# A change to a kernel

A Trainium2 kernel in raw Bass. Each change is traced through the code before it is run; then its result is given, and at the end why.

## The inputs

From the reference program:

~~~python
D_MODEL = 1024
BATCH = 1
SEQ = 512
DEPTH = 2
GRID_W = 64
CTX_LEN = 256
EPS = 1e-6
ROPE_BASE = 10000.0
HEAD_DIM = 64
SWA_HEADS = 6
SWA_KV_HEADS = 2
SWA_WINDOW = 128
SWA_BLOCK = 128
GDN_HEADS = 6
GDN_DK = 64
GDN_DV = 64
GDN_CONV = 5
GDN_CHUNK = 64
MLA_HEADS = 4
MLA_Q_RANK = 192
MLA_KV_RANK = 128
MLA_NOPE = 64
MLA_ROPE = 32
MLA_V = 64
MLA_BLOCK = 128
D_MIX = SWA_HEADS * HEAD_DIM + GDN_HEADS * GDN_DV + MLA_HEADS * MLA_V
GDN_QKV = 2 * GDN_HEADS * GDN_DK + GDN_HEADS * GDN_DV
PROJ_SPLITS = (SWA_HEADS * HEAD_DIM, SWA_KV_HEADS * HEAD_DIM, SWA_KV_HEADS * HEAD_DIM,
               GDN_QKV, GDN_HEADS * GDN_DV, 4 * GDN_HEADS,
               MLA_Q_RANK, MLA_KV_RANK, MLA_ROPE)
D_PROJ = sum(PROJ_SPLITS)
N_EXPERTS = 64
MOE_TOP_K = 8
MOE_GROUPS = 8
MOE_TOPK_GROUPS = 4
D_EXPERT = 256
D_SHARED = 256
ROUTED_SCALE = 2.5
MOE_BLOCK = 128
kernel_name = "hybrid_dit_hymba_swa_gdn_mla_moe"
~~~

The reference program's inputs, by name, type and shape:

~~~text
x: float32 [1, 512, 1024]
c: float32 [1, 1024]
ctx: float32 [1, 256, 1024]
c_ctx: float32 [1024]
ada_w: float32 [2, 1024, 6144]
ada_b: float32 [2, 6144]
mix_norm_pre: float32 [2, 1024]
mix_norm_post: float32 [2, 1024]
ffn_norm_pre: float32 [2, 1024]
ffn_norm_post: float32 [2, 1024]
w_in: float32 [2, 1024, 2552]
w_out: float32 [2, 1024, 1024]
swa_sink: float32 [2, 6]
gdn_conv_w: float32 [2, 5, 1152]
gdn_a_log: float32 [2, 2, 6]
gdn_dt_bias: float32 [2, 2, 6]
gdn_norm_w: float32 [2, 64]
mla_q_norm: float32 [2, 192]
mla_w_uq: float32 [2, 192, 384]
mla_kv_norm: float32 [2, 128]
mla_w_ukv: float32 [2, 128, 512]
router_w: float32 [2, 1024, 64]
router_bias: float32 [2, 64]
expert_w_gate: float32 [2, 64, 1024, 256]
expert_w_up: float32 [2, 64, 1024, 256]
expert_w_down: float32 [2, 64, 256, 1024]
shared_w_gate: float32 [2, 1024, 256]
shared_w_up: float32 [2, 1024, 256]
shared_w_down: float32 [2, 256, 1024]
~~~

## The kernel

This version passes the check below. Parts that the changes do not touch are left out, as marked.

~~~python
import numpy as np
import concourse.bass as bass
from concourse import mybir
from contextlib import ExitStack
F32 = mybir.dt.float32
I32 = mybir.dt.int32
ACT = mybir.ActivationFunctionType
ALU = mybir.AluOpType
AX = mybir.AxisListType
P = 128
D = 1024
DK = D // P
NLAYER = 2
SEQ, CTXN = 512, 256
NLT, NT = SEQ // P, (SEQ + CTXN) // P
NTOK = NT * P
EPS = 1e-6
GRID_W = 64
SWA_H, SWA_KV, HD = 6, 2, 64
GH = 6
MH, MNOPE, MROPE = 4, 64, 32
# ... lines 22 to 27 left out
W_VB = SWA_KV * HD + 4 * GH
# ... lines 29 to 31 left out
GCH = 3 * GH * HD
# ... lines 33 to 39 left out
NE, TOPK, DE = 64, 8, 256
# ... lines 41 to 45 left out
QUAD = 32
QUADS = P // QUAD
# ... lines 48 to 51 left out
def n_units(nq):
    return n_blocks(nq) // HALVES
def shape_constants():
    parts, at = {}, {}
# ... lines 56 to 76 left out
    def rope(dim):
# ... lines 78 to 82 left out
        for k, pos in enumerate((t // GRID_W, t % GRID_W)):
            ang = (pos.astype(np.float32)[:, None] * inv[None, :]).astype(np.float32).astype(np.float64)
            for s in range(2):
                c = k * half + s * n
                cos[:SEQ, c:c + n] = np.cos(ang)
                sin[:SEQ, c:c + n] = np.sin(ang) * (-1 if s == 0 else 1)
        lay = lambda a: a.reshape(NT, P, dim).transpose(1, 0, 2).reshape(P, NT * dim)
        return np.concatenate([lay(cos), lay(sin)], 1)
# ... lines 91 to 97 stand in the diff
    for k, v in parts.items():
        at[k] = (n, n + v.shape[1])
        n += v.shape[1]
    return np.ascontiguousarray(np.concatenate([np.asarray(v, np.float64) for v in parts.values()], 1)
# ... lines 102 to 130 left out
        self.tensor, self.words, self.used = tensor, words, []
# ... lines 132 to 154 left out
ARENA_WORDS = 53208
WRING = 5
LOW = 3
WSLOT = DK * 2 * DE + 2 * D
def plan_at(nq):
    n, m = n_blocks(nq) + 2 * HALVES, n_units(nq) + 2
    return n, n + m, n + m + NE + 1
def build(nc, A, out):
    C_AT = shape_constants()[1]
    S_AT, NSMALL = small_layout()
    NCONST = max(b for _, b in C_AT.values())
    dram = lambda name, shape, dt=F32: nc.dram_tensor(name, shape, dt).ap()
    xres = dram("xres", (NTOK, D))
    h2_dram = dram("h2", (NTOK, D))
# ... lines 169 to 176 stand in the diff
        sbuf = arena.take
        psum = outer.enter_context(nc.psum_tensor("psum", [P, 8, 512], F32))
        const = sbuf(outer, "const", [P, NCONST])
# ... lines 180 to 184 left out
        def cst(name, a=0, b=None):
            lo, hi = C_AT[name]
            return const[:, lo + a:(lo + b if b is not None else hi)]
# ... lines 188 to 208 left out
        SHIFT = 64
        ROOMS = (NT * GCH + 6 * NTOK, (4 + 2 * MH) * NTOK + NT * MH * HD)
        def phase_modulation(xt, x_in):
            NB = 4
            st, S = ExitStack(), Sems(nc, "mod")
            with st:
# ... lines 215 to 220 left out
                w_in = [S(f"w_in{r}") for r in range(NB)]
# ... lines 222 to 308 left out
                                last = nc.tensor.matmul(psum[:, 2 * (n % 2) + c, :], cst("ones"),
                                                        diag[:, n % 2, c * 512:(c + 1) * 512], start=True, stop=True)
# ... lines 311 to 318 left out
        def carve(block):
            at = [0]
            def piece(*shape):
                n = int(np.prod(shape))
                assert at[0] + n <= block.shape[1]
                ap = block[:, at[0]:at[0] + n]
                at[0] += n
                if len(shape) > 1:
                    names = [f"d{k}" for k in range(len(shape))]
                    ap = ap.rearrange(f"p ({' '.join(names)}) -> p {' '.join(names)}", **dict(zip(names[1:], shape[1:])))
                return ap
            return piece
        def front_rows(featroom, l):
            first = carve(featroom)
            return first(2 if l else NT, D), first(D), first(2, D)
# ... lines 334 to 340 stand in the diff
                assert units <= at and at + DK * 384 <= units + 6 * NTOK
                self.wt = arena.tensor[0:P, at:at + DK * 384]
                self.sems = Sems(nc, "next")
                self.x_out, self.w_in = self.sems("x_out"), self.sems("w_in")
        def phase_front(l, nq, vb, featroom, lateroom, X, x_in, nxt):
# ... lines 346 to 362 left out
            with st:
# ... lines 364 to 378 left out
                mh = sbuf(st, "mh", [P, 12])
# ... lines 380 to 386 left out
                w_in, up_in = [nxt.w_in if l and r == 0 else S(f"w_in{r}") for r in range(3)], S("up_in")
                const_in = S("const_in")
# ... lines 389 to 396 stand in the diff
                    S("fsq_done"), S("fss_done"), S("rn_done"), S("unit_done"), S("u_turned"), S("u_out"))
# ... lines 398 to 404 left out
                with nc.Block() as block:
                    @block.sync
                    def _(sp):
                        def load_chan(c):
                            sp.dma_start(wt[:, WOFF[c]:WOFF[c] + DK * 384].rearrange("p (k n) -> p k n", n=384),
                                         A["w_gdn"][l][:, :, c * 384:(c + 1) * 384]).then_inc(w_in[c], 16)
                        def load_tok(c):
                            sp.wait_ge(prod, 6 * (c + 1))
                            a, w = sum(TOKC[:c]), TOKC[c]
                            sp.dma_start(wt[:, WOFF[c]:WOFF[c] + DK * w].rearrange("p (k n) -> p k n", n=w),
                                         A["w_tok"][l][:, :, a:a + w]).then_inc(w_in[c], 16)
                        if l:
                            sp.wait_ge(nxt.x_out, 16 * NT)
# ... lines 418 to 421 left out
                        if l == 0:
                            sp.dma_start(const[:, P:], A["const"][:, P:]).then_inc(const_in, 16)
# ... lines 424 to 434 stand in the diff
                            sp.wait_ge(z_ready, i + 1)
# ... lines 436 to 443 stand in the diff
                        pool.wait_ge(set_up, 1)
                        for i in range(normed, NT):
                            pool.wait_ge(ms_done, i - normed + 1)
                            nc.gpsimd.tensor_tensor(hss[:, i:i + 1], hss[:, i:i + 1], mh[:, 0:1], ALU.pow).then_inc(rstd, 1)
                        for a, b in ((0, PAD), (PAD + SEQ, CTX0), (CW - PAD, CW)):
                            nc.gpsimd.memset(chan[:, :, a:b], 0.0).then_inc(set_up, 1)
                        for i in range(NT):
                            pool.wait_ge(fss_done, i + 1)
                            nc.gpsimd.tensor_tensor(nrm[:, i], nrm[:, i], mh[:, :], ALU.pow).then_inc(rn_done, 1)
                        for i in range(NT):
                            pool.wait_ge(cms_done, i + 1)
                            nc.gpsimd.tensor_tensor(ss[:, i], ss[:, i], mh[:, 0:2], ALU.pow).then_inc(rs_done, 1)
# ... lines 456 to 806 left out
        def phase_attention(l, nq, vb, sqT, skT, mqT, mkT, mv, cat):
# ... lines 808 to 818 left out
            NU = len(units)
# ... lines 820 to 994 left out
        def phase_gdn_prepare(l, vb, feat, gqT, gkT, U, WT, QT, IT, KO, gS):
# ... lines 996 to 1000 left out
            with st:
                X = sbuf(st, "Xl", [P, 4, GW])
# ... lines 1003 to 1282 left out
        def phase_gdn_scan(l, nq, U, WT, QT, IT, KO, gS, ob, wo, ct, sz, w_in, c_in):
# ... lines 1284 to 1293 left out
            with st:
# ... lines 1295 to 1303 left out
                with nc.Block() as block:
# ... lines 1305 to 1390 left out
                    def _(act):
                        for t in range(NSTEP):
# ... lines 1393 to 1397 left out
                            for d in range(2):
                                i, r = orders[d][t] // 2, orders[d][t] % 2
                                dst = late[half(r), (t + 1) % 2] if second_visit(t) else ob[half(r), i]
                                nc.scalar.copy(hq(dst), psum[half(r), 2 + 2 * d:4 + 2 * d, :].rearrange("p q (m n) -> p q m n", n=P)[:, :, 0:3, 0:HD]).then_inc(o_copied, 1)
                S.end()
        def token_weights(ch, i, wk, route_keep):
            sel, wn, d8, big = route_keep
            V = nc.vector
            ch(V.tensor_tensor(big[:, :, :], sel[:, i].unsqueeze(1).to_broadcast([P, 8, NE]),
                               d8[:, i].unsqueeze(2).to_broadcast([P, 8, NE]), ALU.is_equal))
            ch(V.tensor_tensor(big[:, :, :], big[:, :, :], wn[:, i].unsqueeze(1).to_broadcast([P, 8, NE]), ALU.mult))
            ch(V.tensor_reduce(wk[:, i], big[:, :, :], AX.X, ALU.add))
# ... lines 1410 to 1416 stand in the diff
            NB, NU = n_blocks(nq), n_units(nq)
            NUC, NBC = NU + 2, NB + 2 * HALVES
            T_LATE, T_FREE, T_END = plan_at(nq)
            wo, rows, cT, ct = merge_room(W)
# ... lines 1421 to 1424 left out
            with st:
# ... lines 1426 to 1439 left out
                mh = sbuf(st, "mh4", [P, GH])
# ... lines 1441 to 1454 left out
                di = sbuf(st, "di", [P, nq, 8], I32)
# ... lines 1456 to 1461 left out
                sel, wn, d8, big = route_keep
                yb = hh
                po = xT.rearrange("p r (k n) -> p r k n", k=TOPK)
                bo = [ap[:, 0:TOPK * NU].rearrange("p (k n) -> p k n", n=NU) for ap in (xt[2], tt)]
                SLOTS = {s: (2 * (s - 3), 2 * (s - 3) + 1) for s in range(3, 3 + nq // 2)}
# ... lines 1467 to 1474 left out
                turned_c, hT_ready, lg_prod, score_done, step, mh_set = (
# ... lines 1476 to 1478 left out
                m_ready, pos_done, ends_ready, pos_taken, col_done, cmp_ready, be_done, same_ready, hot_ready, hot_used, idx_done = (
                    S("m_ready"), S("pos_done"), S("ends_ready"), S("pos_taken"), S("col_done"), S("cmp_ready"), S("be_done"),
# ... lines 1481 to 1486 stand in the diff
                    @block.sync
                    def _(sp):
# ... lines 1489 to 1499 left out
                        sp.dma_start(wr[:, :, :], A["router"][l]).then_inc(wr_in, 16)
                        for i in range(2, nq):
                            load(i)
                            if i == 2:
                                sp.dma_start(w_gu[:, :, :], A["w_gu"][l * (NE + 1)]).then_inc(ws_in, 16)
# ... lines 1505 to 1524 left out
                        sp.wait_ge(gathered[0], 16 * QUADS)
# ... lines 1526 to 1532 left out
                    def _(pool):
                        nc.gpsimd.memset(mh[:, :], -0.5).then_inc(mh_set, 1)
                        pool.wait_ge(mh_set, 1)
                        def power(wait, r, sem, i):
                            pool.wait_ge(wait, i + 1)
                            nc.gpsimd.tensor_tensor(r[:, i], r[:, i], mh[:, 0:r.shape[2]], ALU.pow).then_inc(sem, 1)
                        power(ms1, r1, p1, 0)
                        power(ms1, r1, p1, 1)
                        for i in range(nq):
                            if i + 2 < nq:
# ... lines 1543 to 1549 stand in the diff
                            nc.gpsimd.tensor_tensor(hid[:, t % 2], sg[:, t % 2], su_[:, t % 2], ALU.mult).then_inc(hid_ready, 1)
                        for r in range(2):
                            pool.wait_ge(h_out[r], 16 * len(range(r, nq, 2)))
# ... lines 1553 to 1560 stand in the diff
                        def square_head(i):
                            if i >= 2:
                                act.wait_ge(ms1, i - 1)
                            nc.scalar.activation(sq[:, i % 2], ob[:, i], ACT.Square).then_inc(gate_done, 1)
                        def take_cat(i):
# ... lines 1566 to 1568 left out
                            nc.scalar.copy(two(cT[:, i % 2]), psum[:, 0:2, :]).then_inc(cT_ready, 1)
# ... lines 1570 to 1574 left out
                        def square_x(i):
                            act.wait_ge(x_ready, i + 1)
                            act.dma_start(xres[i * P:(i + 1) * P, :], xt[i % 3]).then_inc(x_out[i % 3], 16)
# ... lines 1578 to 1585 left out
                        def gate_shared(t):
# ... lines 1587 to 1590 left out
                            nc.scalar.copy(su_[:, t % 2], psum[:, 2 + t % 2, DE:2 * DE]).then_inc(up_done, 1)
                        def take_hidden(t):
# ... lines 1593 to 1595 left out
                            nc.scalar.copy(hTe[:, t % 2], psum[:, 7, 0:DE]).then_inc(hTe_ready, 1)
                        def take_shared(t):
# ... lines 1598 to 1601 left out
                            else:
# ... lines 1603 to 1612 stand in the diff
                            nc.scalar.copy(two(rows[:, j, s]), psum[:, 4 + 2 * (n % 2):6 + 2 * (n % 2), :]).then_inc(row_copied, 1)
# ... lines 1614 to 1636 left out
                        take_hidden(0)
# ... lines 1638 to 1645 stand in the diff
                    @block.tensor
                    def _(pe):
# ... lines 1648 to 1655 left out
                        def project(i):
                            if i == 0:
                                pe.wait_ge(w_in, 16)
# ... lines 1659 to 1703 left out
                        def shared_out(t):
# ... lines 1705 to 1714 left out
                                last = nc.tensor.matmul(psum[:, 0, i * NE:(i + 1) * NE], cst("before") if j == i else cst("ones"), M[:, j],
                                                        start=(j == 0), stop=(j == i))
# ... lines 1717 to 1725 left out
                                nc.tensor.matmul(psum[:, 1, 0:NE], cst("ones"), M[:, j], start=(j == 0), stop=(j == nq - 1))
# ... lines 1727 to 1729 left out
                            nc.tensor.matmul(psum[0:NE, 1, 0:1], ends[0:1, :], cst("ones")[0:1, 0:1], start=True, stop=True).then_inc(col_done, 1)
                        def block_experts():
                            pe.wait_ge(cmp_ready, -(-NB // P))
                            nc.tensor.matmul(psum[0:1, 1, 0:NB], cst("ones")[0:NE, 0:1], cmpb[:, :], start=True, stop=True).then_inc(be_done, 1)
# ... lines 1734 to 1753 left out
                                last = nc.tensor.matmul(psum[:, 4 + 2 * (n % 2) + c, :], cst("ones"), hh[:, n % 2, c * 512:(c + 1) * 512],
                                                        start=True, stop=True)
# ... lines 1756 to 1794 left out
                    def _(dve):
# ... lines 1796 to 1899 left out
                        V.tensor_tensor(sel[:, :, :], pos, tmpe[:, :].unsqueeze(1).to_broadcast([P, nq, NE]), ALU.add).then_inc(pos_taken, 1)
                        dve.wait_ge(pos_taken, 1)
                        ch(V.tensor_tensor(sel[:, :, :], sel[:, :, :], M[:, :, :], ALU.mult))
                        for i in range(nq):
# ... lines 1904 to 1910 stand in the diff
                        ch(V.tensor_copy(b8[:, :, :], di[:, :, :]))
# ... lines 1912 to 1920 left out
                        for i in range(nq):
# ... lines 1922 to 1925 left out
                            V.tensor_tensor(bo[i % 2], cst("iota", 0, NU).unsqueeze(1).to_broadcast([P, TOPK, NU]),
                                            b8[:, i].unsqueeze(2).to_broadcast([P, TOPK, NU]), ALU.is_equal).then_inc(same_ready, 1)
                        ch(V.memset(idx[:, NU:NUC], 0))
                        dve.wait_ge(be_done, 1)
                        ch(V.tensor_scalar(bf[:, 0:NB], psum[0:1, 1, 0:NB], 1.0, float(NE), ALU.add, ALU.min))
# ... lines 1931 to 1937 stand in the diff
                        ch(V.memset(bf[:, NB:NBC], float(NE)))
# ... lines 1939 to 1950 left out
                        ch(V.tensor_scalar(plan[:, T_FREE:T_FREE + NE], plan[:, T_FREE:T_FREE + NE], 1, None, ALU.logical_shift_right))
                        ch(V.tensor_scalar(plan[:, T_END - 1:T_END], plan[:, T_END - 1:T_END], 2, None, ALU.logical_shift_right))
                        for i in range(2):
                            token_weights(ch, i, wk, route_keep)
# ... lines 1955 to 1961 stand in the diff
            with st:
                sbuf(st, "W_top", [P, (WRING - LOW - 1) * WSLOT], place=w0 + (LOW + 1) * WSLOT)
# ... lines 1964 to 1966 left out
                yb = [sbuf(st, f"yb{r}", [P, D], place=ARENA_WORDS - (2 - r) * D) for r in range(2)]
                sg = sbuf(st, "sg", [P, 2, DE])
                carved = carve(sz.rearrange("p r n -> p (r n)"))
                hid = [carved(DE) for r in range(2)]
                hT = [carved(DE), spare]
                y_out = [S("y_out0"), S("y_out1")]
# ... lines 1973 to 1979 stand in the diff
                def slot(eng, u, h):
                    return eng.value_load(plan[0:1, bass.ds(HALVES * u + h, 1)], min_val=0, max_val=(WRING - 1) * WSLOT)
                def late_expert(eng, u):
                    return eng.value_load(plan[0:1, bass.ds(u + T_LATE, 1)], min_val=2, max_val=NE - 1)
# ... lines 1984 to 1991 left out
                with nc.Block() as block:
                    @block.sync
                    def _(sp):
                        free = {}
                        def load_gu(e):
                            free[e] = sp.value_load(plan[0:1, T_FREE + e - WRING:T_FREE + e - WRING + 1], min_val=1, max_val=NU)
                            sp.wait_ge(gu_done, free[e])
                            sp.wait_ge(g_in[e % 2], 16 * (e // 2))
                            at = e % WRING * WSLOT
                            sp.dma_start(W[:, at:at + GU], A["w_gu"][l * (NE + 1) + 1 + e].rearrange("p k n -> p (k n)")).then_inc(g_in[e % 2], 16)
                        def load_dn(e):
                            sp.wait_ge(units_done, free[e])
                            sp.wait_ge(d_in[e % 2], 16 * (e // 2))
                            at = e % WRING * WSLOT + GU
                            sp.dma_start(W[:, at:at + DN], A["w_dn"][l * (NE + 1) + 1 + e].rearrange("p k n -> p (k n)")).then_inc(d_in[e % 2], 16)
# ... lines 2007 to 2011 left out
                        for r in range(2):
# ... lines 2013 to 2019 stand in the diff
                        sp.wait_ge(rows_in, 32)
                        sp.wait_ge(stores_done, 2)
                    @block.gpsimd
                    def _(pool):
                        def gather(u):
                            if u >= 2:
# ... lines 2026 to 2041 stand in the diff
                        rows_of = lambda k, h: slice(k * P + h * BR, k * P + (h + 1) * BR)
                        def gate_up(u, r, at):
                            pe.wait_ge(lg_ready, u + 1)
                            pe.wait_ge(xT_ready, u + 1)
# ... lines 2046 to 2075 left out
                        later = later_pairs(pe)
# ... lines 2077 to 2086 left out
                        for r in range(2):
                            pe.wait_ge(gathered[r], 16 * QUADS * later + 32 * QUADS)
# ... lines 2089 to 2091 left out
                    def _(act):
# ... lines 2093 to 2095 left out
                        def send(u, r, n):
# ... lines 2097 to 2105 stand in the diff
                            else:
# ... lines 2107 to 2115 stand in the diff
                        copy_gu(e, at)
# ... lines 2117 to 2120 left out
                        with act.Fori(0, NU // 2 - 1) as i:
                            with act.If(later > i):
                                for r in range(2):
                                    e, at = late_expert(act, 2 * i + r + 3), slot(act, 2 * i + r + 3, 1)
                                    gate(2 * i + r + 2, r)
# ... lines 2126 to 2131 stand in the diff
                    @block.vector
                    def _(dve):
                        def copy_gu(e, at):
                            if e is None:
                                first_weights(dve, g_in)
                            else:
                                wait_weights(dve, g_in, e)
                            nc.vector.tensor_copy(late_gu[:, 0:GU // 2], W[:, bass.ds(at, GU // 2)]).then_inc(lg_ready, 1)
                        def copy_dn(e, at):
                            if e is None:
                                first_weights(dve, d_in)
                            else:
                                wait_weights(dve, d_in, e)
                            nc.vector.tensor_copy(late_dn[:, :], W[:, bass.ds(at + GU, DN)]).then_inc(ldn_ready, 1)
# ... lines 2146 to 2161 left out
                        later = later_pairs(dve)
# ... lines 2163 to 2183 left out
                                    right(2 * i + r + 1, 1 - r, 16 * i + 16 + 16 * r)
# ... lines 2185 to 2194 stand in the diff
            st, S = ExitStack(), Sems(nc, f"cb{l}")
            with st:
                if nxt:
                    nxt.xlast = sbuf(st, "xlast", [P, NT - NLT, D])
                    gain = sbuf(st, "gain3", [P, DK])
                    shift = sbuf(st, "shift3", [P, DK])
# ... lines 2201 to 2207 stand in the diff
                dg = sbuf(st, "dg", [P, 2, TOPK, P])
# ... lines 2209 to 2212 left out
                mh = sbuf(st, "mh5", [P, 1])
                gathered = [S(f"gathered{q}") for q in range(NG)]
                x_out = nxt.x_out if nxt else S("x_out")
                step, used, summed, left_squared, right_squared, ms_done, rs_done, x_ready, mh_set = (
                    S("step"), S("used"), S("summed"), S("left_squared"), S("right_squared"), S("ms_done"), S("rs_done"), S("x_ready"), S("mh_set"))
                diag_ready, spread, rows_ready, dg_ready, right_done = (
                    S("diag_ready"), S("spread"), S("rows_ready"), S("dg_ready"), S("right_done"))
# ... lines 2220 to 2226 stand in the diff
                            if nxt and i == NLT - 1:
                                sp.wait_ge(x_out, 16 * NLT)
                                sp.wait_ge(hx_ready, NLT - 1)
                                sp.dma_start(nxt.wt.rearrange("p (k n) -> p k n", n=384),
                                             A["w_gdn"][l + 1][:, :, 0:384]).then_inc(nxt.w_in, 16)
# ... lines 2232 to 2234 left out
                    def _(pool):
                        def power(i):
                            pool.wait_ge(ms_done, i + 1)
                            nc.gpsimd.tensor_tensor(rs[:, i, 0:1], rs[:, i, 0:1], mh[:, :], ALU.pow).then_inc(rs_done, 1)
# ... lines 2239 to 2261 stand in the diff
                    @block.scalar
                    def _(act):
                        def diagonals(i):
                            if i >= 2:
                                act.wait_ge(summed, i - 1)
# ... lines 2267 to 2271 left out
                        for s in range(NS):
                            act.wait_ge(spread, s + 1)
                            nc.scalar.copy(rows[:, s].rearrange("p (c n) -> p c n", c=2), psum[:, 4 + 2 * s:6 + 2 * s, :]).then_inc(rows_ready, 1)
# ... lines 2275 to 2310 left out
                    def _(pe):
# ... lines 2312 to 2314 left out
                                last = nc.tensor.matmul(psum[:, 4 + 2 * s + c, :], cst("ones"), diag[:, s, c * 512:(c + 1) * 512], start=True, stop=True)
                            last.then_inc(spread, 1)
                        for i in range(nq):
                            pe.wait_ge(dg_ready, i + 1)
                            if i >= 2:
                                pe.wait_ge(right_done, i - 1)
# ... lines 2321 to 2327 stand in the diff
                                j = i - 2
# ... lines 2329 to 2337 left out
                    def _(dve):
# ... lines 2339 to 2358 left out
                        def finish(i):
# ... lines 2360 to 2367 left out
                            nc.vector.tensor_tensor(xnew(i), xs[:, i], a, ALU.add).then_inc(x_ready, 1)
                            dve.wait_ge(x_ready, i + 1)
# ... lines 2370 to 2376 stand in the diff
                                dve.wait_ge(used, n + 1)
                                if i and k == 2:
                                    mean(i - 1)
                                    if follow(i - 2):
# ... lines 2381 to 2389 left out
        def mixer(l, nq, outer_st, nxt):
            keep, feats, att = ExitStack(), ExitStack(), ExitStack()
            with keep:
# ... lines 2393 to 2395 left out
                w0 = max(b for a, b in arena.used) + NT * GH * HD
                with feats:
                    featroom = sbuf(feats, "featroom", [P, ROOMS[0]])
                    if l == 0:
                        X = Sems(nc, "x")
# ... lines 2401 to 2414 left out
                ob = sbuf(outer_st, "ob", [P, NT, GH * HD])
                sbuf(outer_st, "W_low", [P, LOW * WSLOT], place=w0)
                sz = sbuf(outer_st, "sz", [P, 2, GH * HD])
                W = arena.tensor[0:P, w0:w0 + WRING * WSLOT]
                T = Sems(nc, f"ta{l}")
                w_in, c_in = T("w_in"), [T("c_in0"), T("c_in1")]
                wo, rows, cT, ct = merge_room(W)
# ... lines 2422 to 2424 left out
        def run_all():
            nxt = None
            for l in range(NLAYER):
# ... lines 2428 to 2443 stand in the diff
                            xT_ready = X("xT_ready")
# ... lines 2445 to 2461 stand in the diff
    import numpy as _np
# ... lines 2463 to 2466 left out
    L = NLAYER
    cols = lambda v: v.reshape(L, -1, P).transpose(0, 2, 1)
    rows = lambda v: _np.broadcast_to(v.reshape(L, 1, -1), (L, P, v.reshape(L, -1).shape[1]))
# ... lines 2470 to 2509 left out
~~~

## The check

Each version is built for the chip and then run in the instruction-level simulator with its race detector on. The run must end, and the outputs must be finite and agree with the reference within bounds. A version can fail by a data race, a semaphore race, a deadlock, NaN or inf, wrong values, a read of memory that it has not written, or a refusal by the build. The simulator fills memory that was never written with NaN and refuses most reads of bytes that still belong to an earlier tile.

## Change 1, to the kernel above

~~~diff
--- before.py
+++ after.py
@@ -91,7 +91,7 @@
     parts["rope_swa"] = rope(HD)
     parts["rope_mla"] = rope(MROPE)
     parts["gcmp"] = np.tile((np.arange(NGRP)[None, :] < np.arange(NGRP)[:, None]).reshape(1, -1), (P, 1))
-    parts["tokid"] = i[:, None] + P * np.arange(NT)[None, :]
+    parts["slotid"] = (TOPK * (i[:, None, None] + P * np.arange(NT)[None, :, None]) + np.arange(TOPK) + 1).reshape(P, NT * TOPK)
     parts["iota"] = np.tile(np.arange(P)[None, :], (P, 1))
     parts["quad"] = np.repeat(i[:, None] // QUAD, 2, 1)
     n = 0
@@ -169,8 +169,8 @@
     h2_quads = h2_dram.rearrange("t (a n) -> (t a) n", a=QUADS)
     gate_dram = dram("gate", (NTOK, GH * HD))
     cat_dram = dram("cat", (NTOK, D))
-    NBMAX = NT + n_units(NT)
-    y_dram = dram("y_slots", (NBMAX * P, D))
+    y_shared = dram("y_shared", (NTOK, D))
+    y_routed = dram("y_routed", (NTOK * TOPK, D))
     outer = ExitStack()
     with outer:
         arena = Arena(outer.enter_context(nc.sbuf_tensor("arena", [P, ARENA_WORDS], F32)), ARENA_WORDS)
@@ -334,7 +334,7 @@
         class Next:
             def __init__(self, stack, at):
                 nq = NLT
-                sizes = [nq * TOPK, nq * TOPK, SHIFT, NT * 12, ROOMS[0], NT * W_VB, ROOMS[1]]
+                sizes = [nq * TOPK, SHIFT, NT * 12, ROOMS[0], NT * W_VB, ROOMS[1]]
                 self.at = max(b for a, b in arena.used if b <= FIXED) + sum(n + n % 2 for n in sizes)
                 self.hT = sbuf(stack, "hT", [P, DK, NTOK], place=self.at)
                 units = self.at - ROOMS[1] - NT * W_VB - 6 * NTOK
@@ -389,8 +389,6 @@
                 sq_done, ms_done, rstd, step, h_ready, turned, cols_ready, lo_ready, hi_ready = (
                     S("sq_done"), S("ms_done"), S("rstd"), S("step"), S("h_ready"), S("turned"), S("cols_ready"),
                     S("lo_ready"), S("hi_ready"))
-                FULL = NT + NT * TOPK
-                filled = S("filled")
                 prod, out_done, set_up, astep = S("prod"), S("out_done"), S("set_up"), S("astep")
                 conv_done, silu_done, ch_turned, feat_ready = S("conv_done"), S("silu_done"), S("ch_turned"), S("feat_ready")
                 fsq_done, fss_done, rn_done, unit_done, u_turned, u_out = (
@@ -424,11 +422,6 @@
                         sp.dma_start(wuq[:, 0, :], A["w_uq"][l, 0:P, :]).then_inc(up_in, 16)
                         sp.dma_start(wuq[0:QR - P, 1, :], A["w_uq"][l, P:QR, :]).then_inc(up_in, 16)
                         sp.dma_start(wukv[:, :], A["w_ukv"][l]).then_inc(up_in, 16)
-                        if l == 0:
-                            sp.wait_ge(const_in, 16)
-                            for b in range(FULL, NBMAX, 8):
-                                sp.dma_start(y_dram[b * P:(b + 8) * P, :].rearrange("(b p) d -> p b d", p=P),
-                                             const[:, 0:D].unsqueeze(1).to_broadcast([P, 8, D])).then_inc(filled, 16)
                         for c in range(3):
                             load_tok(c)
                         for i in range(nq):
@@ -436,8 +429,6 @@
                             sp.dma_start(gate_dram[i * P:(i + 1) * P, :], zt[:, i % 2]).then_inc(z_out[i % 2], 16)
                         for r in range(2):
                             sp.wait_ge(z_out[r], 16 * (nq // 2))
-                        if l == 0:
-                            sp.wait_ge(filled, 16 * (NBMAX - FULL) // 8)
                     @block.gpsimd
                     def _(pool):
                         nc.gpsimd.memset(mh[:, :], -0.5).then_inc(set_up, 1)
@@ -1410,7 +1401,7 @@
         def turn_rows(r, xg, xT):
             return nc.vector.transpose(xT[:, r].rearrange("p (c b t) -> p b c t", b=QUADS, t=QUAD),
                                        xg[:, r].rearrange("p b (c j) -> p b c j", j=QUAD))
-        def phase_tail(l, nq, ob, W, w0, dest, wk, idx, plan, route_keep, xg, gathered, xT, xT_ready, g_in, d_in, y_out, sz, w_in, c_in, T):
+        def phase_tail(l, nq, ob, W, w0, yidx, wk, idx, plan, route_keep, xg, gathered, xT, xT_ready, g_in, d_in, y_out, sz, w_in, c_in, T):
             st, S = ExitStack(), Sems(nc, f"tl{l}")
             S.all.extend(T.all)
             GW = GH * HD
@@ -1481,6 +1472,7 @@
                     S("same_ready"), S("hot_ready"), S("hot_used"), S("idx_done"))
                 dealt_ready, dealt = S("dealt_ready"), S("dealt")
                 tokf = sbuf(st, "tokf", [P, NU])
+                token = sbuf(st, "token", [P, NU], I32)
                 def y_bank(i):
                     return 2 + 2 * (i % 2)
                 with nc.Block() as block:
@@ -1543,7 +1535,13 @@
                                 power(ms1, r1, p1, i + 2)
                             power(ms2, r2, p2, i)
                             power(ms3, r3, p3, i)
+                        def name_slots(i):
+                            pool.wait_ge(same_ready, i + 1)
+                            nc.gpsimd.tensor_tensor(bo[i % 2], bo[i % 2], cst("slotid", i * TOPK, (i + 1) * TOPK).unsqueeze(2).to_broadcast([P, TOPK, NU]),
+                                                    ALU.mult).then_inc(hot_ready, 1)
                         for t in range(nq):
+                            for i in SLOTS.get(t, ()):
+                                name_slots(i)
                             pool.wait_ge(up_done, t + 1)
                             if t >= 2:
                                 pool.wait_ge(hid_turned, t - 1)
@@ -1553,8 +1551,8 @@
                         pool.wait_ge(idx_done, 1)
                         for b in range(QUADS):
                             nc.gpsimd.indirect_dma_start(xg[:, 0, b], None, h2_quads,
-                                                         bass.IndirectOffsetOnAxis(ap=idx[:, 0, b:b + 1], axis=0)
-                                                         ).then_inc(gathered[0], 16)
+                                                         bass.IndirectOffsetOnAxis(ap=idx[:, 0, b:b + 1], axis=0),
+                                                         bounds_check=QUADS * nq * P - 1, oob_is_err=False).then_inc(gathered[0], 16)
                     @block.scalar
                     def _(act):
                         two = lambda ap: ap.rearrange("p (b n) -> p b n", b=2)
@@ -1603,10 +1601,7 @@
                                 act.wait_ge(y_out[r], 16 * (t // 2))
                             nc.scalar.copy(two(yb[:, r]), psum[:, 4:6, :]).then_inc(yb_ready, 1)
                             act.wait_ge(yb_ready, t + 1)
-                            act.dma_start(y_dram[t * P:(t + 1) * P, :], yb[:, r]).then_inc(y_out[r], 16)
-                        def name_tokens(i):
-                            act.wait_ge(same_ready, i + 1)
-                            nc.scalar.mul(bo[i % 2], bo[i % 2], cst("tokid", i, i + 1)).then_inc(hot_ready, 1)
+                            act.dma_start(y_shared[t * P:(t + 1) * P, :], yb[:, r]).then_inc(y_out[r], 16)
                         def take_row(n):
                             j, s = spreads[n]
                             act.wait_ge(spread_done, n + 1)
@@ -1638,8 +1633,6 @@
                         for s in range(2, nq + 2):
                             if s < nq:
                                 gate_shared(s)
-                            for i in SLOTS.get(s, ()):
-                                name_tokens(i)
                             take_shared(s - 2)
                             if s - 1 < nq:
                                 take_hidden(s - 1)
@@ -1904,7 +1897,6 @@
                             ch(V.max(out=d8[:, i], in_=sel[:, i]))
                         ch(V.tensor_scalar(m8[:, :, :], d8[:, :, :], -1.0, None, ALU.add))
                         ch(V.tensor_copy(di[:, :, :], m8[:, :, :]))
-                        ch(V.tensor_copy(dest[:, :, :], di[:, :, :]))
                         ch(V.tensor_scalar(pi[:, :, :], di[:, :, :], P - 1, None, ALU.bitwise_and))
                         ch(V.tensor_scalar(di[:, :, :], di[:, :, :], 7, None, ALU.logical_shift_right))
                         ch(V.tensor_copy(p8[:, :, :], pi[:, :, :]))
@@ -1931,7 +1923,9 @@
                         for i in range(2, nq):
                             token_weights(ch, i, wk, route_keep)
                         dve.wait_ge(hot_used, nq)
-                        V.tensor_copy(tokf[:, :], psum[:, 0, 0:NU]).then_inc(dealt_ready, 1)
+                        ch(V.tensor_scalar(yidx[:, :], psum[:, 0, 0:NU], -1.0, None, ALU.add))
+                        ch(V.tensor_scalar(token[:, :], yidx[:, :], 3, None, ALU.arith_shift_right))
+                        V.tensor_copy(tokf[:, :], token[:, :]).then_inc(dealt_ready, 1)
                         dve.wait_ge(dealt, 1)
                         V.tensor_scalar(idx[:, 0:NU].rearrange("p u b -> p b u"), psum[:, 1, 0:QUADS * NU].rearrange("p (b u) -> p b u", b=QUADS),
                                         float(QUADS), cst("quad", 0, 1), ALU.mult, ALU.add).then_inc(idx_done, 1)
@@ -1955,7 +1949,7 @@
                         dve.wait_ge(gathered[0], 16 * QUADS)
                         turn_rows(0, xg, xT).then_inc(xT_ready, 1)
                 S.end()
-        def phase_experts(l, nq, W, w0, idx, plan, xs, ys, wk, route_keep, xg, gathered, xT, xT_ready, g_in, d_in, shared_out, sz, spare):
+        def phase_experts(l, nq, W, w0, yidx, idx, plan, xs, ys, wk, route_keep, xg, gathered, xT, xT_ready, g_in, d_in, shared_out, sz, spare):
             NB, NU = n_blocks(nq), n_units(nq)
             T_LATE, T_FREE, T_END = plan_at(nq)
             st, S = ExitStack(), Sems(nc, f"ex{l}")
@@ -1973,7 +1967,9 @@
                 units_done = S("units_done")
                 gu_done, silu_done, hid_ready = S("gu_done"), S("silu_done"), S("hid_ready")
                 hturned, hT_ready, left_done, yv_ready, ys_ready = S("hturned"), S("hT_ready"), S("left_done"), S("yv_ready"), S("ys_ready")
-                stores_done = S("stores_done")
+                stores_done, last_ready = S("stores_done"), S("last_ready")
+                ylast = sbuf(st, "ylast", [P, 2], I32)
+                mark = sbuf(st, "mark", [P, 2])
                 rows_in = S("rows_in")
                 lg_ready, lu_ready, ldn_ready = S("lg_ready"), S("lu_ready"), S("ldn_ready")
                 LEFT, RIGHT = 5, 6
@@ -2013,7 +2009,7 @@
                             sp.wait_ge(g_in[r], 16 * (NE // 2))
                             sp.wait_ge(d_in[r], 16 * (NE // 2))
                             sp.wait_ge(shared_out[r], 16 * len(range(r, nq, 2)))
-                        for r, (rows, source) in enumerate(((ys, y_dram), (xs, xres))):
+                        for r, (rows, source) in enumerate(((ys, y_shared), (xs, xres))):
                             e = NE - WRING + r + 1
                             sp.wait_ge(units_done, sp.value_load(plan[0:1, T_FREE + e:T_FREE + e + 1], min_val=1, max_val=NU))
                             sp.dma_start(rows, source[0:nq * P, :].rearrange("(i p) d -> p i d", p=P)).then_inc(rows_in, 16)
@@ -2026,16 +2022,28 @@
                                 pool.wait_ge(xT_ready, u - 1)
                             for b in range(QUADS):
                                 nc.gpsimd.indirect_dma_start(xg[:, u % 2, b], None, h2_quads,
-                                                             bass.IndirectOffsetOnAxis(ap=idx[:, u, b:b + 1], axis=0)
-                                                             ).then_inc(gathered[u % 2], 16)
+                                                             bass.IndirectOffsetOnAxis(ap=idx[:, u, b:b + 1], axis=0),
+                                                             bounds_check=QUADS * nq * P - 1, oob_is_err=False).then_inc(gathered[u % 2], 16)
+                        def scatter(rows, r):
+                            nc.gpsimd.indirect_dma_start(y_routed, bass.IndirectOffsetOnAxis(ap=rows, axis=0), yb[r][:, :], None,
+                                                         bounds_check=TOPK * nq * P - 1, oob_is_err=False).then_inc(y_out[r], 16)
                         gather(1)
                         later = later_pairs(pool)
+                        for r in range(2):
+                            pool.wait_ge(shared_out[r], 16 * len(range(r, nq, 2)))
+                            pool.dma_start(yb[r][:, 0:2], A["const"][:, 0:2]).then_inc(y_out[r], 16)
                         gather(2)
                         gather(3)
                         for j in range(NU // 2 - 1):
                             with pool.If(later > j):
-                                gather(2 * j + 4)
-                                gather(2 * j + 5)
+                                for r in range(2):
+                                    gather(2 * j + 4 + r)
+                                    pool.wait_ge(ys_ready, 2 * j + r + 1)
+                                    pool.wait_ge(yv_ready, 2 * j + r + 1)
+                                    scatter(yidx[:, 2 * j + r:2 * j + r + 1], r)
+                        pool.wait_ge(last_ready, 2)
+                        for r in range(2):
+                            scatter(ylast[:, r:r + 1], r)
                     @block.tensor
                     def _(pe):
                         half = lambda h: slice(h * BR, (h + 1) * BR)
@@ -2097,9 +2105,6 @@
                             act.wait_ge(left_done, u + 1)
                             act.wait_ge(y_out[r], n)
                             nc.scalar.copy(yb[r][:, 0:512], psum[:, LEFT, :]).then_inc(ys_ready, 1)
-                            act.wait_ge(ys_ready, u + 1)
-                            act.wait_ge(yv_ready, u + 1)
-                            act.dma_start(y_dram[bass.ds(u * P + nq * P, P), :], yb[r][:, :]).then_inc(y_out[r], 16)
                         def copy_gu(e, at):
                             if e is None:
                                 first_weights(act, g_in)
@@ -2107,9 +2112,6 @@
                                 wait_weights(act, g_in, e)
                             nc.scalar.copy(late_gu[:, GU // 2:GU], W[:, bass.ds(at + GU // 2, GU // 2)]).then_inc(lu_ready, 1)
                         copy_gu(None, slot(act, 0, 1))
-                        for r in range(2):
-                            act.wait_ge(shared_out[r], 16 * len(range(r, nq, 2)))
-                            nc.scalar.activation(yb[r][:, 0:2], cst("ones", 0, 2), ACT.Copy).then_inc(y_out[r], 16)
                         later = later_pairs(act)
                         e, at = late_expert(act, 1), slot(act, 1, 1)
                         gate(0, 0)
@@ -2126,6 +2128,8 @@
                                     copy_gu(e, at)
                                     send(2 * i + r + 1, 1 - r, 16 * i + 16 + 16 * r)
                         send(2 * later + 1, 1, 16 * later + 16)
+                        act.wait_ge(ys_ready, 2 * later + 2)
+                        nc.scalar.copy(mark[:, :], cst("ones", 0, 2)).then_inc(last_ready, 1)
                         for r in range(2):
                             act.wait_ge(y_out[r], 16 * later + 32)
                             nc.scalar.copy(sg[:, r, 0:2], yb[r][:, 0:2]).then_inc(stores_done, 1)
@@ -2185,10 +2189,13 @@
                         take_hidden(2 * later + 1, 1)
                         copy_dn(late_expert(dve, 2 * later + 1), slot(dve, 2 * later + 1, 1))
                         right(2 * later + 1, 1, 16 * later + 16)
+                        dve.wait_ge(yv_ready, 2 * later + 2)
+                        nc.vector.tensor_copy(ylast[:, :], yidx[:, bass.ds(2 * later, 2)]).then_inc(last_ready, 1)
                 S.end()
-        def phase_combine(l, nq, dest, wk, xs, ys, nxt):
+        def phase_combine(l, nq, wk, xs, ys, nxt):
             follow = (lambda i: 0 <= i < NLT) if nxt else (lambda i: False)
-            NG = 2 * TOPK
+            PAIR = 2
+            NG = 2 * TOPK // PAIR
             H = D // 2
             NS = 2 if nq > NLT else 1
             last_layer = l == NLAYER - 1
@@ -2201,7 +2208,7 @@
                     sqx_done, xms_done, xr_done, hx_ready, hx_turned, hx_taken, cols_ready = (
                         S("sqx_done"), S("xms_done"), S("xr_done"), S("hx_ready"), S("hx_turned"), S("hx_taken"), S("cols_ready"))
                 xnew = lambda i: nxt.xlast[:, i - NLT] if nxt and i >= NLT else xs[:, i]
-                G = [sbuf(st, f"G{h}", [P, TOPK, D]) for h in range(NG // TOPK)]
+                G = [sbuf(st, f"G{h}", [P, TOPK, D]) for h in range(2)]
                 rows = sbuf(st, "rows3", [P, 2, D])
                 col = sbuf(st, "col3", [P, 2, DK])
                 diag = sbuf(st, "diag3", [P, 2, D])
@@ -2220,7 +2227,19 @@
                 with nc.Block() as block:
                     @block.sync
                     def _(sp):
+                        def load_rows(i):
+                            rows = y_routed[i * P * TOPK:(i + 1) * P * TOPK, :].rearrange("(p k) d -> p k d", k=TOPK)
+                            for k in range(0, TOPK, PAIR):
+                                n = (i * TOPK + k) // PAIR
+                                if i >= 2:
+                                    sp.wait_ge(used, (i - 2) * TOPK + k + PAIR)
+                                    sp.wait_ge(summed, i - 1)
+                                sp.dma_start(G[i % 2][:, k:k + PAIR], rows[:, k:k + PAIR, :]).then_inc(gathered[n % NG], 16)
+                        load_rows(0)
+                        load_rows(1)
                         for i in range(nq):
+                            if i + 2 < nq:
+                                load_rows(i + 2)
                             sp.wait_ge(x_ready, i + 1)
                             dst = out[0, i * P:(i + 1) * P, :] if last_layer else xres[i * P:(i + 1) * P, :]
                             sp.dma_start(dst, xnew(i)).then_inc(x_out, 16)
@@ -2239,23 +2258,9 @@
                         def power_next(i):
                             pool.wait_ge(xms_done, i + 1)
                             nc.gpsimd.tensor_tensor(hss[:, i:i + 1], hss[:, i:i + 1], mh[:, :], ALU.pow).then_inc(xr_done, 1)
+                        nc.gpsimd.memset(mh[:, :], -0.5).then_inc(mh_set, 1)
+                        pool.wait_ge(mh_set, 1)
                         for i in range(nq):
-                            for k in range(TOPK):
-                                n = i * TOPK + k
-                                if i >= 2:
-                                    pool.wait_ge(used, n - NG + 1)
-                                    pool.wait_ge(summed, i - 1)
-                                nc.gpsimd.indirect_dma_start(G[i % 2][:, k], None, y_dram,
-                                                             bass.IndirectOffsetOnAxis(ap=dest[:, i, k:k + 1], axis=0)
-                                                             ).then_inc(gathered[n % NG], 16)
-                                if n == TOPK - 1:
-                                    nc.gpsimd.memset(mh[:, :], -0.5).then_inc(mh_set, 1)
-                                    pool.wait_ge(mh_set, 1)
-                                if k == 1 and i >= 2:
-                                    power(i - 2)
-                                    if follow(i - 3):
-                                        power_next(i - 3)
-                        for i in range(nq - 2, nq):
                             power(i)
                             if follow(i - 1):
                                 power_next(i - 1)
@@ -2321,7 +2326,7 @@
                             nc.tensor.matmul(psum[:, i % 2, :], cst("ident"), ys[:, i, H:D], start=True, stop=False)
                             for k in range(TOPK):
                                 n = i * TOPK + k
-                                pe.wait_ge(gathered[n % NG], 16 * (n // NG) + 16)
+                                pe.wait_ge(gathered[n // PAIR % NG], 16 * (n // PAIR // NG) + 16)
                                 last = nc.tensor.matmul(psum[:, i % 2, :], dg[:, i % 2, k], G[i % 2][:, k, H:D], start=False, stop=(k == TOPK - 1))
                             last.then_inc(summed, 1)
                             if follow(i - 2):
@@ -2370,7 +2375,7 @@
                         for i in range(nq):
                             for k in range(TOPK):
                                 n = i * TOPK + k
-                                dve.wait_ge(gathered[n % NG], 16 * (n // NG) + 16)
+                                dve.wait_ge(gathered[n // PAIR % NG], 16 * (n // PAIR // NG) + 16)
                                 nc.vector.scalar_tensor_tensor(out=acc[:, i % 2, 0:H], in0=G[i % 2][:, k, 0:H], scalar=wk[:, i, k:k + 1],
                                                                in1=acc[:, i % 2, 0:H] if k else ys[:, i, 0:H],
                                                                op0=ALU.mult, op1=ALU.add).then_inc(used, 1)
@@ -2428,16 +2433,16 @@
                 nq = NT if l < NLAYER - 1 else NLT
                 moe = ExitStack()
                 with moe:
-                    dest = sbuf(moe, "dest", [P, nq, TOPK], I32)
                     wk = sbuf(moe, "wk", [P, nq, TOPK])
                     with ExitStack() as ring:
                         with ExitStack() as st:
                             ob, W, w0, sz, w_in, c_in, T = mixer(l, nq, ring, nxt)
-                            above = carve(sbuf(ring, "above", [P, 2 * D + plan_at(nq)[2] + (n_units(nq) + 2) * QUADS + (2 * nq + 8) * NE], place=w0 + WRING * WSLOT))
+                            above = carve(sbuf(ring, "above", [P, 2 * D + plan_at(nq)[2] + (n_units(nq) + 2) * QUADS + (2 * nq + 8) * NE + n_units(nq)], place=w0 + WRING * WSLOT))
                             xT = above(2, D)
                             idx = above((n_units(nq) + 2) * QUADS).bitcast(I32).rearrange("p (u b) -> p u b", b=QUADS)
                             plan = above(plan_at(nq)[2])[0:1].bitcast(I32)
                             sel, wn, big = above(nq, NE), above(nq, NE), above(8, NE)
+                            yidx = above(n_units(nq)).bitcast(I32)
                             d8 = sbuf(ring, "d8", [P, nq, 8])
                             xg = ob.rearrange("p i n -> p (i n)")[:, 0:2 * D].rearrange("p (r b n) -> p r b n", r=2, b=QUADS)
                             X = Sems(nc, f"xg{l}")
@@ -2445,17 +2450,17 @@
                             gathered = [X("gathered0"), X("gathered1")]
                             g_in, d_in = [X("g_even"), X("g_odd")], [X("d_even"), X("d_odd")]
                             shared_out = [X("shared_out0"), X("shared_out1")]
-                            phase_tail(l, nq, ob, W, w0, dest, wk, idx, plan, (sel, wn, d8, big), xg, gathered, xT, xT_ready,
+                            phase_tail(l, nq, ob, W, w0, yidx, wk, idx, plan, (sel, wn, d8, big), xg, gathered, xT, xT_ready,
                                        g_in, d_in, shared_out, sz, w_in, c_in, T)
                         ys, xs = [W[:, r * WSLOT:r * WSLOT + nq * D].rearrange("p (i d) -> p i d", d=D) for r in range(2)]
-                        phase_experts(l, nq, W, w0, idx, plan, xs, ys, wk, (sel, wn, d8, big), xg, gathered, xT, xT_ready,
+                        phase_experts(l, nq, W, w0, yidx, idx, plan, xs, ys, wk, (sel, wn, d8, big), xg, gathered, xT, xT_ready,
                                       g_in, d_in, shared_out, sz, ob.rearrange("p i n -> p (i n)")[:, 2 * D:2 * D + DE])
                         X.end()
                     sbuf(moe, "ys", [P, nq * D], place=w0)
                     sbuf(moe, "xs", [P, nq * D], place=w0 + WSLOT)
                     with ExitStack() as turned_st:
                         nxt = Next(turned_st, w0 + WSLOT) if l < NLAYER - 1 else None
-                        phase_combine(l, nq, dest, wk, xs, ys, nxt)
+                        phase_combine(l, nq, wk, xs, ys, nxt)
         run_all()
 _OUT = ((1, SEQ, D), "float32")
 def kernel(**inputs):
~~~

### Trace

1. Hunks in order.
   - Constants: `tokid` (NT=6 columns) becomes `slotid` (48 columns).
   - DRAM: `y_dram` becomes `y_shared` (768 rows) and `y_routed` (6144 rows).
   - `Next.sizes` loses one `nq*TOPK`.
   - Front phase: `filled`, `FULL` and the fill DMAs with their waits go.
   - Tail: `dest` gives way to `yidx`, and tile `token` is added. Slot naming moves from ScalarE `name_tokens` to GpSimd `name_slots`. Gathers get `bounds_check`. `yidx` is made from PSUM bank 0.
   - Experts: `last_ready`, `ylast` and `mark` are added, the ScalarE stores become Pool `scatter`s, and `y_out` is primed by a DMA.
   - Combine: plain SP loads of `y_routed` in pairs, `NG` becomes 8, and the semaphore indices are divided by PAIR.
   - Run: `above` grows by NU words for `yidx`, and arguments are renamed.

2. Constants. `slotid` at tile i, partition p, choice k is 8*(p+128i)+k+1: first 1, last 8*767+7+1 = 6144. Subtracting 1 gives 0..6143, which matches 6144 rows. `cst("slotid", i*TOPK, (i+1)*TOPK)` is [P,8]; `unsqueeze(2)` broadcast to [P,8,NU] matches `bo`. All operands are fp32 in SBUF, which GpSimd may use. The values lie far below 2^24.

3. The fill. Before, `y_dram` had rows filled from block `FULL` on. Combine now reads `y_routed[i*1024:(i+1)*1024]`, and every (token, k) is one slot. Each row is written by one scatter if all tokens are dealt. The fill and its two waits leave together, and `const_in` keeps its own increment. No dangling wait on `filled` is printed.

4. Empty slots. The matmul sum there is 0, so `yidx` = -1, `token` = -1 >> 3 = -1, and `idx` = -4+quad, from -4 to -1. Does a negative index fall to the bounds check? `oob_is_err=False` is passed on gathers and scatters. How a negative value is compared is not printed, and the Trainium skill does not say. Skipped gather rows would leave earlier `ob` bytes, which were written. This stays open without counting as a fault.

5. Slot naming, layer 0, nq = 6. `SLOTS = {s: (2*(s-3), 2*(s-3)+1) for s in range(3, 3 + nq // 2)}` gives 3:(0,1), 4:(2,3), 5:(4,5). The new Pool loop is `for t in range(nq)`, so t = 0..5. At t=3 it names 0 and 1, at t=4 it names 2 and 3, at t=5 it names 4 and 5. `hot_ready` reaches 6. The old ScalarE loop ran s = 2..7 and met the same keys.

6. Does the Pool queue block the expert chain in layer 0? At t=3 Pool waits on `same_ready` 1 before forming hidden tile 3. The DVE order of the routing work and the TensorE order of the hidden-transposes are in lines left out, so this cannot be traced to a cycle.

7. Slot naming, layer 1. `nq = NT if l < NLAYER - 1 else NLT` gives nq = 512/128 = 4. SLOTS is built from `range(3, 5)`: 3:(0,1), 4:(2,3). The old ScalarE loop was `for s in range(2, nq + 2)`, that is s = 2,3,4,5, and it reached key 4. The new Pool loop has t = 0,1,2,3. At t=0,1,2 `SLOTS.get` returns `()`; at t=3 it names tiles 0 and 1. There is no t=4. Is there a later call? After the loop Pool goes to `for r in range(2): pool.wait_ge(h_out[r], ...)`, then `pool.wait_ge(idx_done, 1)`, then the gathers. The line numbers around the hunk are continuous there, and no `name_slots` stands among them. `name_slots(2)` and `name_slots(3)` are therefore never issued in layer 1.

8. Consequence. `hot_ready` stops at 2. The removed ScalarE function was the other printed source of increments, and the diff gives no new one. DVE executes `dve.wait_ge(hot_used, nq)`, a wait for 4. `hot_used` counts uses of the named one-hots; the PE matmuls that consume `bo` and their wait on `hot_ready` are in left-out lines. Since `hot_ready` exists to hand `bo` to them, tiles 2 and 3 cannot be used and `hot_used` stays at 2. DVE never reaches `idx_done`, Pool stays at `pool.wait_ge(idx_done, 1)`, and `xT_ready` for layer 1 never comes. Nothing breaks the wait.

9. Expert stores, layer 0. `y_out[r]` gets 16 from the priming DMA, 16 per pass of `later`, and 16 from the last scatter: 16*later+32, equal to the wait in ScalarE's final loop. Within pair j, r, the scatter waits on `ys_ready` and `yv_ready` at 2j+r+1, so both halves of `yb[r]` are present. ScalarE's reuse waits on `y_out[r]` at n. The last pair uses `ylast`, copied after `yv_ready` 2*later+2, and `mark` follows `ys_ready` 2*later+2, so `last_ready` = 2 covers both halves. The Trainium skill's DMA page says only the full increment shows that data landed; these waits ask for full multiples.

10. Combine. Pair n = (8i+k)/2 has semaphore n % 8. For i=0, n=0..3; for i=1, n=4..7; for i=2, n=8 returns to semaphore 0 and the reader waits for 32. SP's reload at i=2, k=0 waits on `used` 2 and `summed` 1, so both readers of G[0] rows 0 and 1 are done. `load_rows(i+2)` precedes the wait on `x_ready` i+1, and `summed` and `used` do not depend on that store. The `mh` memset is waited before `power`. No cycle appears.

11. Space. The constants grow 42 words, `token` adds NU in the tail, and `above` adds NU. `dest` frees 48 words in layer 0, matching the removed entry of `Next.sizes`. The full total needs left-out lines and cannot be formed.

12. Weighing. Negative indices and the unseen space total are possible troubles only. The missing key 4 in layer 1 is plain arithmetic and holds on every schedule. The forecast is that layer 0 proceeds and layer 1's tail stalls, with DVE waiting for `hot_used` 4.

Verdict before the run: it deadlocks (chance of passing: 4 in 100).

### Result

The version deadlocked.

~~~text
DeadlockException: Deadlock detected!
simulate(): machine quiescent with 52 timeline(s) still parked — deadlock:
  core 0 I-20830: parked on SemWait { wait: SyncWait { sync_type: semaphore, id: 152, ant_name: Some("tl1_dn_prod"), wait_mode: sem_ge_imm, wait_value: Some(4), wait_reg: None }, receive_overhead_ns: 0 }
  core 0 I-20885: parked on SemWait { wait: SyncWait { sync_type: semaphore, id: 164, ant_name: Some("tl1_idx_done"), wait_mode: sem_ge_imm, wait_value: Some(1), wait_reg: None }, receive_overhead_ns: 8 }
  core 0 I-21000: parked on SemWait { wait: SyncWait { sync_type: semaphore, id: 150, ant_name: Some("tl1_hid_turned"), wait_mode: sem_ge_imm, wait_value: Some(4), wait_reg: None }, receive_overhead_ns: 4 }
  core 0 I-21318: parked on SemWait { wait: SyncWait { sync_type: semaphore, id: 162, ant_name: Some("tl1_hot_ready"), wait_mode: sem_ge_imm, wait_value: Some(3), wait_reg: None }, receive_overhead_ns: 29 }
[cut]
~~~

## Trying a fix

Steps 7 and 8 found this fault. `tl1_hot_ready` is parked at 3, the first missing increment, and `tl1_idx_done` at 1 is Pool beyond its loop. `tl1_hid_turned` and `tl1_dn_prod` at 4 likely follow; the message is cut. Pool must also name the slots of key 4.

~~~diff
--- before.py
+++ after.py
@@ -1547,4 +1547,7 @@
                                 pool.wait_ge(hid_turned, t - 1)
                             nc.gpsimd.tensor_tensor(hid[:, t % 2], sg[:, t % 2], su_[:, t % 2], ALU.mult).then_inc(hid_ready, 1)
+                        for t in range(nq, nq + 2):
+                            for i in SLOTS.get(t, ()):
+                                name_slots(i)
                         for r in range(2):
                             pool.wait_ge(h_out[r], 16 * len(range(r, nq, 2)))
~~~

Layer 1 now names tiles 2 and 3 after hidden tile 3, so `hot_ready` reaches 4. In layer 0 keys 6 and 7 are absent, so nothing is issued twice. Pool needs no later hidden turn before these calls, so no cycle shows. No space is added. Layer 1's experts and combine have not run yet, and the final values, including the handling of empty slots at -1, could still hide a second fault. That risk looks moderate. Chance of passing: 85 in 100.

The patched version passed the check.

The pass confirms that the calls for key 4 were all that the check lacked, and that layer 1's experts and combine pass too; the version was not run on a chip. The patch cures the fault and gives up nothing of the change. The only waits it adds are those on `same_ready` inside the two `name_slots` calls, which each naming needs. "Pool must also name" is too strong: ScalarE did this naming before. That the two waits at 4 follow was a guess at left-out TensorE lines.

## Why change 1 failed

The deciding rule comes from the code's own counts: a wait for at least a count needs increments that add up to it, and the naming in layer 1 issues two increments of `hot_ready`, each of 1, where the message shows a wait for the third. Before the change ScalarE's `for s in range(2, nq + 2)` protected these lines: its range ran past `nq` and met every key of SLOTS in both layers. A chip would hang too (not run); the Trainium skill's page on debugging hangs lists unsatisfiable semaphore waits as a cause.

The trace in hindsight. The forecast was right, and steps 7 and 8 decided it. Step 11 is false at "matching the removed entry of `Next.sizes`": that entry uses `nq = NLT`, so it is 4*8 = 32 words, not 48.

Step 8 inferred a TensorE wait on `hot_ready` from left-out lines; the message shows a wait on that semaphore, though it does not name the engine. Step 12's DVE wait for `hot_used` 4 is not in the printed part of the message. Step 6's layer 0 doubt is settled for the simulator, since the stall is in layer 1. Step 4's negative indices are unchanged in the patched version, which passed, so they are settled for the simulator only.

To carry over. When per-tile work keyed by a table moves from one engine's loop to another's, list the new loop's trips against every key for each layer's `nq`, the smallest included, and compare the increments with the waits.
